# A change to a kernel

A Trainium2 kernel in Tile. Each change is traced through the code before it is run; then its result is given, and at the end why.

## The reference

~~~python
import math
import jax, jax.numpy as jnp
from jax import lax
import numpy as np
D_MODEL = 1024
BATCH = 1
SEQ = 2048
DEPTH = 1
GRID_W = 64
ROPE_THETA = 10000.0
Q_BLOCK = 128
EPS = 1e-6
MLA_HEADS = 8
Q_LORA = 384
KV_LORA = 256
MLA_NOPE = 64
MLA_ROPE = 32
MLA_V = 64
MLA_QK = MLA_NOPE + MLA_ROPE
GQA_HEADS = 8
GQA_KV_HEADS = 2
GQA_HD = 64
IN_SPLITS = (Q_LORA, KV_LORA, MLA_ROPE, GQA_HEADS * GQA_HD, GQA_KV_HEADS * GQA_HD, GQA_KV_HEADS * GQA_HD)
IN_WIDTH = sum(IN_SPLITS)
MLA_OUT = MLA_HEADS * MLA_V
GQA_OUT = GQA_HEADS * GQA_HD
MIX_WIDTH = MLA_OUT + GQA_OUT
D_FF = int(math.ceil((8 * D_MODEL / 3) / 256) * 256)
kernel_name = "hybrid_mla_gqa_axial_encoder_block"
def rmsnorm(x, g):
    xf = x.astype(jnp.float32)
    y = xf * lax.rsqrt(jnp.mean(xf * xf, axis=-1, keepdims=True) + EPS)
    return (y * g.astype(jnp.float32)).astype(x.dtype)
def axial_angles(rows, d_rot):
    d_ax = d_rot // 2
    inv = ROPE_THETA ** (-(jnp.arange(0, d_ax, 2, dtype=jnp.float32) / d_ax))
    row = jnp.repeat(jnp.arange(rows, dtype=jnp.float32), GRID_W)
    col = jnp.tile(jnp.arange(GRID_W, dtype=jnp.float32), rows)
    return row[:, None] * inv[None, :], col[:, None] * inv[None, :]
def rotate(x, ang):
    n = x.shape[-1] // 2
    c = jnp.cos(ang)[:, None, :].astype(x.dtype)
    s = jnp.sin(ang)[:, None, :].astype(x.dtype)
    x1, x2 = x[..., :n], x[..., n:]
    return jnp.concatenate([x1 * c - x2 * s, x1 * s + x2 * c], axis=-1)
def axial_rope(x, ang_r, ang_c):
    d_ax = x.shape[-1] // 2
    return jnp.concatenate([rotate(x[..., :d_ax], ang_r), rotate(x[..., d_ax:], ang_c)], axis=-1)
def blocked_attention(q, k, v, scale):
    B, S, H, D = q.shape
    Hk = k.shape[2]
    G = H // Hk
    Dv = v.shape[-1]
    nb = S // Q_BLOCK
    kf = k.astype(jnp.float32)
    vf = v.astype(jnp.float32)
    qb = q.reshape(B, nb, Q_BLOCK, Hk, G, D).transpose(1, 0, 3, 4, 2, 5)
    def one_block(qblk):
        s = jnp.einsum('bkgqd,bskd->bkgqs', qblk.astype(jnp.float32), kf) * scale
        p = jax.nn.softmax(s, axis=-1)
        return jnp.einsum('bkgqs,bskd->bkgqd', p, vf)
    o = lax.map(one_block, qb)
    o = o.transpose(1, 0, 4, 2, 3, 5).reshape(B, S, H * Dv)
    return o.astype(q.dtype)
def setup_inputs(seed: int = 0) -> dict:
    key = jax.random.key(seed)
    ks = jax.random.split(key, 20)
    L = DEPTH
    def w(k, shape, fan_in):
        return jax.random.normal(k, shape, jnp.float32) * (fan_in ** -0.5)
    def gain(k, n):
        return 1.0 + 0.02 * jax.random.normal(k, (L, n), jnp.float32)
    return {
        "x": jax.random.normal(ks[0], (BATCH, SEQ, D_MODEL), jnp.float32),
        "norm1_g": gain(ks[1], D_MODEL),
        "w_in": w(ks[2], (L, D_MODEL, IN_WIDTH), D_MODEL),
        "q_a_norm_g": gain(ks[3], Q_LORA),
        "w_q_b": w(ks[4], (L, Q_LORA, MLA_HEADS * MLA_QK), Q_LORA),
        "kv_a_norm_g": gain(ks[5], KV_LORA),
        "w_kv_b": w(ks[6], (L, KV_LORA, MLA_HEADS * (MLA_NOPE + MLA_V)), KV_LORA),
        "mla_q_norm_g": gain(ks[7], MLA_QK),
        "mla_k_norm_g": gain(ks[8], MLA_QK),
        "gqa_q_norm_g": gain(ks[9], GQA_HD),
        "gqa_k_norm_g": gain(ks[10], GQA_HD),
        "mla_out_norm_g": gain(ks[11], MLA_OUT),
        "gqa_out_norm_g": gain(ks[12], GQA_OUT),
        "w_o": w(ks[13], (L, MIX_WIDTH, D_MODEL), MIX_WIDTH),
        "norm2_g": gain(ks[14], D_MODEL),
        "w_gate": w(ks[15], (L, D_MODEL, D_FF), D_MODEL),
        "w_up": w(ks[16], (L, D_MODEL, D_FF), D_MODEL),
        "w_down": w(ks[17], (L, D_FF, D_MODEL), D_FF),
    }
def reference(x, norm1_g, w_in, q_a_norm_g, w_q_b, kv_a_norm_g, w_kv_b,
              mla_q_norm_g, mla_k_norm_g, gqa_q_norm_g, gqa_k_norm_g,
              mla_out_norm_g, gqa_out_norm_g, w_o, norm2_g, w_gate, w_up, w_down):
    B, S, _ = x.shape
    rows = S // GRID_W
    ang_r_mla, ang_c_mla = axial_angles(rows, MLA_ROPE)
    ang_r_gqa, ang_c_gqa = axial_angles(rows, GQA_HD)
    offsets = list(np.cumsum(IN_SPLITS)[:-1])
    for l in range(DEPTH):
        h = rmsnorm(x, norm1_g[l])
        p = h @ w_in[l]
        cq, ckv, kpe, gq, gk, gv = jnp.split(p, offsets, axis=-1)
        cq = rmsnorm(cq, q_a_norm_g[l])
        q_a = (cq @ w_q_b[l]).reshape(B, S, MLA_HEADS, MLA_QK)
        ckv = rmsnorm(ckv, kv_a_norm_g[l])
        kv = (ckv @ w_kv_b[l]).reshape(B, S, MLA_HEADS, MLA_NOPE + MLA_V)
        k_nope, v_a = kv[..., :MLA_NOPE], kv[..., MLA_NOPE:]
        k_pe = jnp.broadcast_to(kpe[:, :, None, :], (B, S, MLA_HEADS, MLA_ROPE))
        k_a = jnp.concatenate([k_nope, k_pe], axis=-1)
        q_a = rmsnorm(q_a, mla_q_norm_g[l])
        k_a = rmsnorm(k_a, mla_k_norm_g[l])
        q_a = jnp.concatenate([q_a[..., :MLA_NOPE], axial_rope(q_a[..., MLA_NOPE:], ang_r_mla, ang_c_mla)], axis=-1)
        k_a = jnp.concatenate([k_a[..., :MLA_NOPE], axial_rope(k_a[..., MLA_NOPE:], ang_r_mla, ang_c_mla)], axis=-1)
        o_a = blocked_attention(q_a, k_a, v_a, MLA_QK ** -0.5)
        q_b = rmsnorm(gq.reshape(B, S, GQA_HEADS, GQA_HD), gqa_q_norm_g[l])
        k_b = rmsnorm(gk.reshape(B, S, GQA_KV_HEADS, GQA_HD), gqa_k_norm_g[l])
        v_b = gv.reshape(B, S, GQA_KV_HEADS, GQA_HD)
        q_b = axial_rope(q_b, ang_r_gqa, ang_c_gqa)
        k_b = axial_rope(k_b, ang_r_gqa, ang_c_gqa)
        o_b = blocked_attention(q_b, k_b, v_b, GQA_HD ** -0.5)
        mixed = jnp.concatenate([rmsnorm(o_a, mla_out_norm_g[l]), rmsnorm(o_b, gqa_out_norm_g[l])], axis=-1)
        x = x + mixed @ w_o[l]
        h2 = rmsnorm(x, norm2_g[l])
        x = x + (jax.nn.silu(h2 @ w_gate[l]) * (h2 @ w_up[l])) @ w_down[l]
    return x
_drawn_inputs = setup_inputs
def setup_inputs(seed=0):
    import zlib
    import numpy as np
    out = dict(_drawn_inputs(seed))
    spreads = {}
    factors = {'q_a_norm_g': 5.767,
     'kv_a_norm_g': 2.945,
     'mla_q_norm_g': 5.577,
     'mla_k_norm_g': 4.836,
     'gqa_q_norm_g': 4.744,
     'gqa_k_norm_g': 4.756,
     'mla_out_norm_g': 5.149,
     'gqa_out_norm_g': 5.424,
     'norm2_g': 5.124}
    for name, (base, spread) in spreads.items():
        noise = np.random.default_rng([zlib.crc32(name.encode()), seed]).standard_normal(out[name].shape)
        drawn = base * np.exp(spread * noise) if base else spread * noise
        out[name] = __import__('jax').numpy.asarray(drawn.astype(out[name].dtype))
    for name, factor in factors.items():
        out[name] = (out[name] * factor).astype(out[name].dtype)
    return out
~~~

## The kernel

This version passes the check below. Parts that the changes do not touch are left out, as marked.

~~~python
import math
from contextlib import ExitStack
import numpy as np
import concourse.bass as bass
import concourse.tile as tile
from concourse import mybir
from concourse.masks import make_identity
from concourse._compat import with_exitstack
F32 = mybir.dt.float32
F32R = mybir.dt.float32r
BF16 = mybir.dt.bfloat16
AF = mybir.ActivationFunctionType
ALU = mybir.AluOpType
AX = mybir.AxisListType
PSUM = bass.MemoryType.PSUM
DRAM = bass.MemoryType.DRAM
P = 128
S = 2048
NT = S // P
D = 1024
KD = D // P
QL, KVL, ROPE, NOPE, QK, VD = 384, 256, 32, 64, 96, 64
H = 8
HD = 64
GKV = 2
FF = 2816
NF = FF // P
NP = NF // 2
EPS = 1e-6
GRID_W = 64
TAB = 2 * HD + 2 * ROPE
VW = 130
CH = 512
NCH = S // CH
def _bc(ap, axis, shape):
    return ap.unsqueeze(axis).to_broadcast(shape)
@with_exitstack
# ... lines 38 to 44 left out
):
# ... lines 46 to 49 left out
    w_gate, w_up, w_down = w_gate[0], w_up[0], w_down[0]
    dram = ctx.enter_context(tc.tile_pool(name="dram", bufs=1, space=DRAM))
    const = ctx.enter_context(tc.tile_pool(name="const", bufs=1))
    d_qh = dram.tile([H, QK, S], F32, name="d_qh")
    d_ql = dram.tile([H, QK, S], F32, name="d_ql")
    d_kh = dram.tile([H, QK, S], F32, name="d_kh")
    d_kl = dram.tile([H, QK, S], F32, name="d_kl")
    d_gqh = dram.tile([H, HD, S], F32, name="d_gqh")
    d_gql = dram.tile([H, HD, S], F32, name="d_gql")
    d_gkh = dram.tile([GKV, HD, S], F32, name="d_gkh")
    d_gkl = dram.tile([GKV, HD, S], F32, name="d_gkl")
    d_v = dram.tile([H + GKV, P, NT, VW], F32, name="d_v")
    d_one = dram.tile([1, S], F32, name="d_one")
    d_x1 = dram.tile([NT, P, D], F32, name="d_x1")
    d_h = dram.tile([NCH, P, KD, CH], F32, name="d_h")
    d_g = dram.tile([2, 4, NP, P, CH], F32, name="d_g")
    ident = const.tile([P, P], F32, name="ident")
# ... lines 67 to 69 left out
    BANKS = {"sc": 4, "mx": 2, "px": 1, "py": 1}
    TURN = ["sc", "mx", "px", "sc", "sc", "mx", "sc", "py"]
    turn = [0]
    def pst(tag=None):
        uid[0] += 1
        if "a" in pools:
            return pools["a"].tile([P, CH], F32, tag="pa", name=f"pa_{uid[0]}")
        if tag is None:
            tag = TURN[turn[0] % len(TURN)]
            turn[0] += 1
        return pools["b"].tile([P, CH], F32, tag=tag, name=f"{tag}_{uid[0]}", bufs=BANKS[tag])
    def store(dst, src):
        nc.sync.dma_start(dst, src.bitcast(F32))
    def fetch(dst, src):
        nc.sync.dma_start(dst.bitcast(F32), src)
    NG = 23
    C_QA, C_KVA, C_MO, C_GO, C_N2, C_Q, C_K, C_IN = 0, 3, 5, 9, 13, 21, 22, 23
    grow1 = const.tile([KD, P], F32, name="grow1")
    grow = const.tile([NG, P], F32, name="grow")
    gcol = const.tile([P, NG + KD], F32, name="gcol")
    grq = const.tile([P, ROPE], F32, name="grq")
    grk = const.tile([P, ROPE], F32, name="grk")
    ggq = const.tile([P, HD], F32, name="ggq")
    ggk = const.tile([P, HD], F32, name="ggk")
# ... lines 94 to 97 left out
    def load_gains():
        for g, c, n in ((q_a_norm_g, C_QA, 3), (kv_a_norm_g, C_KVA, 2), (mla_out_norm_g, C_MO, 4),
                        (gqa_out_norm_g, C_GO, 4), (norm2_g, C_N2, 8)):
            nc.sync.dma_start(grow[c:c + n, :], g.rearrange("o (k p) -> (o k) p", p=P))
        nc.sync.dma_start(grow[C_Q:C_Q + 1, 0:NOPE], mla_q_norm_g[:, 0:NOPE])
        nc.sync.dma_start(grow[C_K:C_K + 1, 0:NOPE], mla_k_norm_g[:, 0:NOPE])
        nc.sync.dma_start(grq, mla_q_norm_g[0, NOPE:QK].partition_broadcast(P))
        nc.sync.dma_start(grk, mla_k_norm_g[0, NOPE:QK].partition_broadcast(P))
    small = ctx.enter_context(tc.tile_pool(name="small", bufs=4))
    def rstd(dst, src, n):
        uid[0] += 1
        m = src.shape[-1]
        v = small.tile([P, 16], F32, tag="rv", name=f"rv_{uid[0]}")[:, 0:m]
        t = small.tile([P, 16], F32, tag="rt", name=f"rt_{uid[0]}")[:, 0:m]
        nc.vector.tensor_scalar(out=v, in0=src, scalar1=1.0 / n, scalar2=EPS,
                                op0=ALU.mult, op1=ALU.add)
        nc.scalar.activation(out=t, in_=v, func=AF.Sqrt)
        nc.vector.reciprocal(dst, t)
        nc.vector.tensor_tensor(out=v, in0=v, in1=dst, op=ALU.mult)
        nc.vector.scalar_tensor_tensor(out=t, in0=v, scalar=-0.5, in1=dst, op0=ALU.mult, op1=ALU.mult)
        nc.vector.scalar_tensor_tensor(out=dst, in0=t, scalar=1.5, in1=dst, op0=ALU.add, op1=ALU.mult)
    def split_w(hi, lo, raw, col):
        nc.scalar.activation(out=hi, in_=raw, func=AF.Copy, scale=gcol[:, col:col + 1])
        nc.vector.scalar_tensor_tensor(out=lo, in0=raw, scalar=gcol[:, col:col + 1], in1=hi,
                                       op0=ALU.mult, op1=ALU.subtract)
    def mm3(dst, ah, al, bh, bl, first, last):
        nc.tensor.matmul(dst, ah, bh, start=first, stop=False)
        nc.tensor.matmul(dst, ah, bl, start=False, stop=False)
        nc.tensor.matmul(dst, al, bh, start=False, stop=last)
    def transpose_split(hi, lo, src, n):
        for b0 in range(0, n, 4):
            m = min(4, n - b0)
            tp = pst()
            for j in range(m):
                nc.tensor.transpose(tp[:, j * P:(j + 1) * P], src[:, (b0 + j) * P:(b0 + j + 1) * P], ident)
            hv = hi[:, b0:b0 + m, :].rearrange("p a b -> p (a b)")
            lv = lo[:, b0:b0 + m, :].rearrange("p a b -> p (a b)")
            nc.scalar.copy(hv, tp[:, 0:m * P])
            nc.vector.tensor_tensor(out=lv, in0=tp[:, 0:m * P], in1=hv, op=ALU.subtract)
    a_in, a_rest, a_ps = ExitStack(), ExitStack(), ExitStack()
    awi = a_in.enter_context(tc.tile_pool(name="awi", bufs=1))
    aw = a_rest.enter_context(tc.tile_pool(name="aw", bufs=1, side="right"))
    a1 = a_rest.enter_context(tc.tile_pool(name="a1", bufs=1, side="right"))
    a2 = a_rest.enter_context(tc.tile_pool(name="a2", bufs=2, side="right"))
    pools["a"] = a_ps.enter_context(tc.tile_pool(name="pa", bufs=8, space=PSUM))
    def gain_cols(src, c, n):
        gps = pst()
        nc.tensor.transpose(gps[:, 0:n], src, ident[:n, :n])
        nc.vector.tensor_copy(gcol[:, c:c + n], gps[:, 0:n])
    WIN = 1440
    wih = [awi.tile([P, WIN], F32R, name=f"wih{k}") for k in range(KD)]
    wil = [awi.tile([P, WIN], F32R, name=f"wil{k}") for k in range(KD)]
    wqh = [aw.tile([P, H * QK], F32R, name=f"wqh{k}") for k in range(3)]
    wql = [aw.tile([P, H * QK], F32R, name=f"wql{k}") for k in range(3)]
    wkh = [aw.tile([P, H * P], F32R, name=f"wkh{k}") for k in range(2)]
    wkl = [aw.tile([P, H * P], F32R, name=f"wkl{k}") for k in range(2)]
    slots = (("stg", a2), ("qst0", a1), ("stg", a2), ("qst1", a1), ("kst0", a1), ("kst1", a1))
    slot = [0]
    def load_w(w, k, cuts, hi, lo, col):
        for c0, c1 in cuts:
            tag, pool = slots[slot[0] % len(slots)]
            slot[0] += 1
            raw = pool.tile([P, c1 - c0], F32, tag=tag, name=f"raw_{col}_{k}_{c0}")
            nc.sync.dma_start(raw, w[k * P:(k + 1) * P, c0:c1])
            split_w(hi[:, c0:c1], lo[:, c0:c1], raw, col)
    st = {}
    def a_load(t):
        d = st[t] = {}
        d["x"] = xt = a2.tile([P, D], F32, tag="x", name=f"x_{t}")
        nc.sync.dma_start(xt, x[t * P:(t + 1) * P, :])
    def a_tab(t):
        d = st[t]
        d["tab"] = tab = a2.tile([P, TAB], F32, tag="tab", name=f"tab_{t}")
        nc.sync.dma_start(tab, rope_tab[t * P:(t + 1) * P, :])
    def a_t1(t):
        d = st[t]
        d["ss"] = ss = a2.tile([P, 4], F32, tag="ss", name=f"ss_{t}", bufs=3)
        junk = a1.tile([P, D], F32, tag="junk", name=f"jx_{t}")
        nc.scalar.activation(out=junk, in_=d["x"], func=AF.Square, accum_out=ss[:, 0:1])
        d["xh"] = a1.tile([P, KD, P], F32R, tag="xh", name=f"xh_{t}")
        d["xl"] = a1.tile([P, KD, P], F32R, tag="xl", name=f"xl_{t}")
        transpose_split(d["xh"], d["xl"], d["x"], KD)
    P_GQA = (("pg", 672, 512), ("pv", 1184, 256))
    P_MLA = (("pc", 0, 384), ("pk", 384, 288))
    def a_p(t, chunks):
        d = st[t]
        ss = d["ss"]
        for nm, c0, n in chunks:
# ... lines 186 to 189 left out
            if nm == "pc":
                d["craw"] = craw = a2.tile([P, 672], F32, tag="craw", name=f"craw_{t}")
                nc.vector.tensor_copy(craw[:, 0:384], pt[:, 0:384])
                junk = a1.tile([P, D], F32, tag="junk", name=f"jc_{t}")
                nc.scalar.activation(out=junk[:, 0:QL], in_=pt[:, 0:QL], func=AF.Square,
                                     accum_out=ss[:, 1:2])
            elif nm == "pk":
                nc.vector.tensor_copy(craw[:, 384:672], pt[:, 0:288])
                junk = a1.tile([P, D], F32, tag="junk", name=f"jk_{t}")
# ... lines 199 to 202 left out
    def a_scal1(t):
        d = st[t]
        d["r"] = r = a2.tile([P, 8], F32, tag="r", name=f"r_{t}", bufs=3)
# ... lines 206 to 208 left out
        for nm, g in (("tq", ggq), ("tk", ggk)):
            d[nm] = tg = a2.tile([P, 2 * HD], F32, tag=nm, name=f"{nm}_{t}")
# ... lines 211 to 216 left out
    def a_scal2(t):
        d = st[t]
        ss, r = d["ss"], d["r"]
        nc.vector.tensor_scalar(out=r[:, 2:5], in0=ss[:, 1:4], scalar1=r[:, 1:2], scalar2=None,
                                op0=ALU.mult)
        rstd(r[:, 5:6], r[:, 2:3], QL)
        rstd(r[:, 6:7], r[:, 3:4], KVL)
        nc.vector.tensor_scalar(out=r[:, 5:7], in0=r[:, 5:7], scalar1=r[:, 0:1], scalar2=None,
                                op0=ALU.mult)
        d["r2"] = r2 = a2.tile([P, 2], F32, tag="r2", name=f"r2_{t}", bufs=3)
        nc.vector.tensor_tensor(out=r2, in0=r[:, 5:7], in1=r[:, 5:7], op=ALU.mult)
    def rope(dst, src, cc, sn, nh, dim, nm, eng=None):
        eng = eng or nc.gpsimd
        t1 = a1.tile([P, H, HD], F32, tag="t1", name=f"t1_{nm}")
        t2 = a1.tile([P, H, HD], F32, tag="t2", name=f"t2_{nm}")
        n = dim // 4
        shp = [P, nh, dim]
        eng.tensor_tensor(out=t1[:, 0:nh, 0:dim], in0=src, in1=_bc(cc, 1, shp), op=ALU.mult)
# ... lines 235 to 240 left out
        eng.tensor_tensor(out=dst, in0=t1[:, 0:nh, 0:dim], in1=t2[:, 0:nh, 0:dim], op=ALU.add)
    def head_sums(dst, src, nh, dim, nm):
        junk = a1.tile([P, D], F32, tag="junk", name=f"jh_{nm}")
        jv = junk[:, 0:nh * dim].rearrange("p (h d) -> p h d", d=dim)
        nc.scalar.activation(out=jv, in_=src, func=AF.Square)
        nc.vector.tensor_reduce(out=dst, in_=jv, axis=AX.X, op=ALU.add)
    def a_gqa(t, eng=None):
        d = st[t]
        r = d["r"]
        d["gqo"] = gqo = a1.tile([P, H, HD], F32, tag="gqo", name=f"gqo_{t}")
        d["gko"] = gko = a1.tile([P, GKV, HD], F32, tag="gko", name=f"gko_{t}")
        hs = a2.tile([P, H + GKV], F32, tag="hs", name=f"hs_{t}")
# ... lines 253 to 263 left out
        d["vst"] = vst = a2.tile([P, H + GKV, VW], F32R, tag="stg", name=f"vst_{t}")
# ... lines 265 to 271 left out
    def a_t3(t):
        d = st[t]
        d["ch"] = a1.tile([P, 5, P], F32R, tag="ch", name=f"ch_{t}")
        d["cl"] = a1.tile([P, 5, P], F32R, tag="cl", name=f"cl_{t}")
        transpose_split(d["ch"], d["cl"], d["craw"], 5)
    def a_qkv(t):
# ... lines 278 to 280 left out
        d["qo"] = qo = a1.tile([P, H, QK], F32, tag="qo", name=f"qo_{t}")
        d["ko"] = ko = a1.tile([P, H, QK], F32, tag="ko", name=f"ko_{t}")
        hs = a2.tile([P, 2, H], F32, tag="hm", name=f"hm_{t}")
        rn = a2.tile([P, 2, H], F32, tag="rn", name=f"rn_{t}")
        kp = a2.tile([P, 1, ROPE], F32, tag="kp", name=f"kp_{t}")
# ... lines 286 to 334 left out
    def a_t4m(t, which="qk"):
        d = st.pop(t) if which[-1] == "k" else st[t]
        tok = slice(t * P, (t + 1) * P)
        for nm, src, col, dh, dl in (("q", d["qo"], C_Q, d_qh, d_ql), ("k", d["ko"], C_K, d_kh, d_kl)):
            if nm not in which:
                continue
            hi = a1.tile([QK, H, P], F32R, tag=f"{nm}st0", name=f"{nm}sh_{t}")
            lo = a1.tile([QK, H, P], F32R, tag=f"{nm}st1", name=f"{nm}sl_{t}")
# ... lines 343 to 354 left out
    def a_t4g(t):
        d = st[t]
        tok = slice(t * P, (t + 1) * P)
        hi = a1.tile([P, 5, P], F32R, tag="gst0", name=f"gsh_{t}")
        lo = a1.tile([P, 5, P], F32R, tag="gst1", name=f"gsl_{t}")
# ... lines 360 to 386 left out
    one = a1.tile([1, D], F32, tag="junk", name="one")
# ... lines 388 to 420 left out
    op = c_stack.enter_context(tc.tile_pool(name="op", reuse_waits="tile", bufs=2))
    bs = b_stack.enter_context(tc.tile_pool(name="bs", reuse_waits="tile", bufs=2))
    UN = NT // 2
    QHB, QLB = 3, 2
    EXB, PHB, PLB = 3, 5, 6
    AHEAD = 24
    EARLY = 12
    HEADAT = 12
    GQA = dict(
        S=-1.6, E=-0.05, C=0.6, B=1.2, Cq=0.85, Bp=1.9, A=1.4, M=1.7, R=0.65, Sh=1.6, Sc=1.9, px=5.45,
        py=7.45, X=0.6, Y=0.75, Z=0.7, T=3.6, D=1.49,
# ... lines 432 to 434 left out
    MLA = dict(
        S=-1.75, E=-0.05, C=0.7, B=1.4, Cq=0.8, Bp=1.4, A=1.35, M=-4.1, R=0.5, Sh=1.6, Sc=1.2, px=5.9,
        py=7.35, X=1.0, Y=1.1, Z=0.75, T=3.85, D=2.1,
# ... lines 438 to 440 left out
    ORDER = list(range(H, 2 * H)) + list(range(H))
    CHUNKS = len(ORDER) * NCH
    TOTAL = CHUNKS * NT
    WOAT = (TOTAL - 60, TOTAL - 40, TOTAL + 2, TOTAL + 4)
    heads, shared, late, late_v = {}, {}, [], []
    def load_head(n):
# ... lines 447 to 449 left out
        if h < H:
            hd["kh"] = kh = op.tile([QK + 1, S], F32R, tag="op0", name=f"kh_{h}")
            hd["kl"] = kl = op.tile([QK, S], F32R, tag="op1", name=f"kl_{h}")
# ... lines 453 to 455 left out
        else:
# ... lines 457 to 461 left out
            else:
                hd["kk"] = kk = op.tile([P, S], F32R, tag="op0", name=f"kk_{h}")
                hd["k1"] = k1 = op.tile([HD + 1, S], F32R, tag="op1", name=f"k1_{h}")
# ... lines 465 to 475 left out
        if one is not None:
            fetch(one, d_one)
            hd["v"] = v = op.tile([P, NT, VW], F32R, tag="opv", name=f"v_{h}")
# ... lines 479 to 485 left out
    def load_q(u, lo):
        n, c = divmod(u, NCH)
        h = ORDER[n]
        cs = slice(c * CH, (c + 1) * CH)
        if lo:
            ql = bs.tile([QK, CH], F32R, tag="ql", name=f"ql_{u}", bufs=QLB)
# ... lines 492 to 496 left out
        else:
            qh = bs.tile([P, CH], F32R, tag="qh", name=f"qh_{u}", bufs=QHB)
# ... lines 499 to 506 left out
    def mla(u):
        return heads_mla[u // NCH]
    heads_mla = [h < H for h in ORDER]
    def pace(u):
        return MLA if mla(u) else GQA
    def row_sum(i):
        return i % UN in pace(i // UN)["sums"]
    def block(m):
        u, r = divmod(m, NT)
        return (u, r % 4, r // 4) if u == 0 else (u, r // 4, r % 4)
    def max_mm(m):
        u, qt, kc = block(m)
        hd = heads[u // NCH]
        if m % NT == 0:
            cms[u] = (bs.tile([P, 4, 4], F32, tag="cm", name=f"cm_{u}"),
                      bs.tile([P, 4], F32, tag="cx", name=f"cx_{u}"))
# ... lines 523 to 527 left out
            nc.tensor.matmul(pm, qh[0:QK, qt_], hd["kh"][0:QK, ks], start=True, stop=True)
        else:
            nc.tensor.matmul(pm, qh[:, qt_], hd["kk"][:, ks], start=True, stop=True)
    def max_reduce(m):
        u, qt, kc = block(m)
        cm, cx = cms[u]
        nc.vector.tensor_reduce(out=cm[:, qt, kc:kc + 1], in_=pms.pop(m), axis=AX.X, op=ALU.max)
        if kc == 3:
            nc.vector.tensor_reduce(out=cx[:, qt:qt + 1], in_=cm[:, qt, :], axis=AX.X, op=ALU.max)
    def shift_mm(u):
        pcs[u] = pc = pst("mx")
        nc.tensor.transpose(pc[0:4, 0:P], cms.pop(u)[1], ident)
    def shift_row(u):
        cr = bs.tile([4, P], F32R, tag="cr", name=f"cr_{u}")
        nc.scalar.activation(out=cr, in_=pcs.pop(u)[0:4, 0:P], func=AF.Copy, scale=-1.0)
        dst = qs[u, 0][QK:QK + 1, :] if mla(u) else qs[u, 1][HD:HD + 1, :]
        nc.scalar.dma_start(dst.bitcast(F32).rearrange("o (a b) -> o a b", a=4), cr.bitcast(F32))
# ... lines 545 to 551 left out
            nc.tensor.matmul(ps, hd["kh"][0:QK, ks], ql, start=True, stop=False)
            nc.tensor.matmul(ps, hd["kl"][:, ks], qh[0:QK, :], start=False, stop=False)
            nc.tensor.matmul(ps, hd["kh"][:, ks], qh[0:QK + 1, :], start=False, stop=True)
# ... lines 555 to 557 left out
    def expo(g):
        i, e = divmod(g, 2)
        out = scs[g]
        if row_sum(i):
            if e == 0:
                exs[i] = bw.tile([P, 2, CH], F32, tag="ex", name=f"ex_{i}", bufs=EXB)
            out = exs[i][:, e]
        nc.scalar.activation(out=out, in_=scs.pop(g) if row_sum(i) else out, func=AF.Exp,
                             scale=(QK if mla(g // NT) else HD) ** -0.5)
    def part(tiles, tag, i, bufs):
        if i not in tiles:
            tiles[i] = bw.tile([P, 2, CH], F32R, tag=tag, name=f"{tag}_{i}", bufs=bufs)
        return tiles[i]
    def high(g):
        i, e = divmod(g, 2)
        nc.scalar.copy(part(phs, "ph", i, PHB)[:, e], scs[g])
    def low(g):
        i, e = divmod(g, 2)
        nc.vector.tensor_tensor(out=part(pls, "pl", i, PLB)[:, e], in0=scs.pop(g), in1=phs[i][:, e],
                                op=ALU.subtract)
    def high_unit(i):
        nc.scalar.copy(part(phs, "ph", i, PHB), exs[i])
    def low_unit(i):
        nc.gpsimd.tensor_tensor(out=part(pls, "pl", i, PLB), in0=exs.pop(i), in1=phs[i], op=ALU.subtract)
    def add(i):
# ... lines 583 to 589 left out
        else:
            acc = bw.tile([P, 2, CH], F32, tag="acc", name=f"acc_{u}")
# ... lines 592 to 596 left out
    def pv_high(g):
        u, kt = divmod(g, NT)
        if kt == 0:
            pxs[u] = pst("px")
        v = heads[u // NCH]["v"]
        nc.tensor.matmul(pxs[u], v[:, kt, 0:P], phs[g // 2][:, g % 2], start=kt == 0, stop=kt == NT - 1)
    def pv_low(g):
        u, kt = divmod(g, NT)
        i, e = divmod(g, 2)
        if kt == 0:
            pys[u] = pst("py")
        v, py = heads[u // NCH]["v"], pys[u][0:VD + 1, :]
        if row_sum(i):
            nc.tensor.matmul(py, tail1, phs[i][:, e], start=False, stop=False)
        nc.tensor.matmul(py, v[:, kt, VD:P + 1], pls[i][:, e], start=kt == 0, stop=kt == NT - 1)
        if e == 1:
            phs.pop(i)
            pls.pop(i)
    def out_copy(u):
        nc.scalar.copy(xs_[u % 2][0:VD, :], pxs[u][VD:P, :])
    def out_x(u):
        xs = xs_[u % 2]
        nc.vector.tensor_tensor(out=xs[0:VD, :], in0=pxs.pop(u)[0:VD, :], in1=xs[0:VD, :], op=ALU.add)
    def out_y(u):
        o65s[u] = o65 = bw.tile([VD + 1, CH], F32, tag="o65", name=f"o65_{u}")
        nc.vector.tensor_tensor(out=o65, in0=pys.pop(u)[0:VD + 1, :], in1=xs_[u % 2], op=ALU.add)
    def out_mm(u):
        o65 = o65s.pop(u)
        acc = accs.pop(u)[0]
        pts[u] = pt = pst("mx")
        pv = pt.rearrange("p (a b) -> p a b", b=P)
        for j in range(4):
            js = slice(j * P, (j + 1) * P)
            nc.tensor.transpose(pv[:, j, 0:VD + 1], o65[:, js], ident[0:VD + 1, 0:VD + 1])
            nc.tensor.matmul(pv[:, j, VD + 2:VD + 3], acc[:, 0, js], ones, start=True, stop=True)
    def out_div(u):
        n, c = divmod(u, NCH)
        col = heads[n]["col"]
        pv = pts.pop(u).rearrange("p (a b) -> p a b", b=P)
        rd = bw.tile([P, 4, 1], F32, tag="rd", name=f"rd_{u}")
        nc.vector.tensor_copy(rd, pv[:, :, VD + 2:VD + 3])
        nc.vector.tensor_tensor(out=rd, in0=pv[:, :, VD:VD + 1], in1=rd, op=ALU.add)
        nc.vector.reciprocal(rd, rd)
        nc.vector.tensor_tensor(out=o_sb[c][:, :, col:col + VD], in0=pv[:, :, 0:VD],
                                in1=rd.to_broadcast([P, 4, VD]), op=ALU.mult)
    wo = []
    raws = {}
    def load_wo(k):
        raws[k] = raw = (bw if k < 4 else cw).tile([P, D], F32, tag="ex" if k < 4 else "raw", name=f"wr_{k}",
                                                   bufs=EXB if k < 4 else 3)
        nc.sync.dma_start(raw, w_o[k * P:(k + 1) * P, :])
    def split_wo(k):
        wt = (op if k < 4 else gp).tile([P, 2, D], F32R, tag=f"op{k % 2}", name=f"wo_{k}")
        wo.append(wt)
        split_w(wt[:, 0], wt[:, 1], raws.pop(k), C_MO + k)
    cst = {}
    def c_mix(t):
        d = cst[t] = {}
        ms = op.tile([P, 2, KD, P], F32R, tag="opv", name=f"ms_{t}")
        d["mh"], d["ml"] = ms[:, 0], ms[:, 1]
        transpose_split(d["mh"], d["ml"], o_sb[t // 4][:, t % 4, :], KD)
# ... lines 658 to 666 left out
    for dst, src in late + late_v:
# ... lines 668 to 674 left out
    pools["b"] = ctx.enter_context(tc.tile_pool(name="pb", reuse_waits="tile", bufs=1, space=PSUM))
    a_t4m(t)
    a_rest.close()
    os_ = ctx.enter_context(tc.tile_pool(name="os", reuse_waits="tile", bufs=4, side="right"))
    o_sb = [os_.tile([P, 4, D], F32, tag="o", name=f"o_{c}") for c in range(NCH)]
    b0 = b_stack.enter_context(tc.tile_pool(name="b0", reuse_waits="tile", bufs=1))
    bw = b_stack.enter_context(tc.tile_pool(name="bw", reuse_waits="tile", bufs=2))
    ones = b0.tile([P, 1], F32, name="ones")
    nc.gpsimd.memset(ones, 1.0)
    tail1 = b0.tile([P, VD + 1], F32R, name="tail1")
    nc.gpsimd.memset(tail1[:, 0:VD].bitcast(F32), 0.0)
    nc.gpsimd.memset(tail1[:, VD:VD + 1].bitcast(F32), 1.0)
    xs_ = [b0.tile([VD + 1, CH], F32, name=f"xs{i}") for i in range(2)]
# ... lines 688 to 690 left out
    def at(key, fn, *args):
        key = max(key, latest.get(fn, key))
        latest[fn] = key
        ops.append((key, len(ops), fn, args))
        return key
# ... lines 696 to 738 left out
        for _, _, fn, args in ops:
# ... lines 740 to 742 left out
    gp = c_stack.enter_context(tc.tile_pool(name="gp", reuse_waits="tile", bufs=2))
    fw = ctx.enter_context(tc.tile_pool(name="fw", reuse_waits="tile", bufs=2, side="right"))
    cw = c_stack.enter_context(tc.tile_pool(name="cw", reuse_waits="tile", bufs=2))
    for k in range(4, KD):
        load_wo(k)
        split_wo(k)
    with tc.tile_pool(name="c1", reuse_waits="tile", bufs=1) as c1:
        gn2 = c1.tile([P, D], F32, name="gn2")
        nc.sync.dma_start(gn2, norm2_g[0].partition_broadcast(P))
        def c_stat(t):
            d = cst[t]
            o = o_sb[t // 4][:, t % 4, :]
            d["ss"] = ss = c1.tile([P, 4], F32, tag="css", name=f"css_{t}", bufs=4)
            junk = c1.tile([P, CH], F32, tag="cj", name=f"cj_{t}")
            for g in range(2):
                nc.scalar.activation(out=junk, in_=o[:, g * CH:(g + 1) * CH], func=AF.Square,
                                     accum_out=ss[:, g:g + 1])
            rstd(ss[:, 0:2], ss[:, 0:2], CH)
            d["x1"] = c1.tile([P, D], F32, tag="x1", name=f"x1_{t}", bufs=2)
            nc.sync.dma_start(d["x1"], x[t * P:(t + 1) * P, :])
        def c_proj(t):
            d = cst[t]
            x1, ss = d["x1"], d["ss"]
            for g in range(2):
                for n in range(2):
                    cs = slice(n * CH, (n + 1) * CH)
                    pt = pst()
                    for k in range(4 * g, 4 * g + 4):
                        mm3(pt, d["mh"][:, k, :], d["ml"][:, k, :], wo[k][:, 0, cs], wo[k][:, 1, cs],
                            k == 4 * g, k == 4 * g + 3)
                    nc.vector.scalar_tensor_tensor(out=x1[:, cs], in0=pt, scalar=ss[:, g:g + 1], in1=x1[:, cs],
                                                   op0=ALU.mult, op1=ALU.add)
            nc.sync.dma_start(d_x1[t], x1)
            h2 = o_sb[t // 4][:, t % 4, :]
            nc.scalar.activation(out=h2, in_=x1, func=AF.Square, accum_out=ss[:, 2:3])
            rstd(ss[:, 3:4], ss[:, 2:3], D)
            nc.vector.scalar_tensor_tensor(out=h2, in0=x1, scalar=ss[:, 3:4], in1=gn2,
                                           op0=ALU.mult, op1=ALU.mult)
            d["h2"] = h2
        def c_h2(t):
            d = cst.pop(t)
            hs = c1.tile([P, KD, P], F32, tag="hs", name=f"hs_{t}", bufs=2)
            for b0 in (0, 4):
                tp = pst()
                for j in range(4):
                    nc.tensor.transpose(tp[:, j * P:(j + 1) * P], d["h2"][:, (b0 + j) * P:(b0 + j + 1) * P], ident)
                nc.scalar.copy(hs[:, b0:b0 + 4, :].rearrange("p a b -> p (a b)"), tp)
            b, o = divmod(t * P, CH)
            nc.sync.dma_start(d_h[b, :, :, o:o + P], hs)
        c_stat(0)
        for t in range(NT):
# ... lines 794 to 797 left out
            if t > 0:
                c_h2(t - 1)
        c_h2(NT - 1)
    c_stack.close()
    SEVEN = {
        1: (((0, 1), (3, 1)), ((0, 1), (3, 1)), ((0, 1), (3, 1))),
        2: (((2, 1), (3, 1)), ((0, 1),), ((2, 1), (3, -1))),
        3: (((0, 1),), ((1, 1), (3, -1)), ((1, 1), (3, 1))),
        4: (((3, 1),), ((2, 1), (0, -1)), ((0, 1), (2, 1))),
        5: (((0, 1), (1, 1)), ((3, 1),), ((0, -1), (1, 1))),
        6: (((2, 1), (0, -1)), ((0, 1), (1, 1)), ((3, 1),)),
        7: (((1, 1), (3, -1)), ((2, 1), (3, 1)), ((0, 1),)),
    }
    HK = KD // 2
    def operand(hi, lo, terms, get, nm):
        src = get(terms[0][0])
        if len(terms) == 2:
            acc = fw.tile([P, CH], F32, tag="as", name=f"as_{nm}")
            av = acc if len(src.shape) == 2 else acc.rearrange("p (a b) -> p a b", b=src.shape[-1])
            nc.gpsimd.tensor_tensor(out=av, in0=src, in1=get(terms[1][0]),
                                    op=ALU.add if terms[1][1] > 0 else ALU.subtract)
            src = av
        nc.scalar.copy(hi, src)
        nc.vector.tensor_tensor(out=lo, in0=src, in1=hi, op=ALU.subtract)
    def small_operand(shape, terms, get, nm):
        hi = fw.tile(shape, F32R, tag="ah", name=f"ah_{nm}", bufs=5)
        lo = fw.tile(shape, F32R, tag="al", name=f"al_{nm}", bufs=5)
        operand(hi, lo, terms, get, nm)
        return hi, lo
    ORDER7 = (2, 5, 3, 4, 1, 6, 7)
    with tc.tile_pool(name="gu", reuse_waits="tile", bufs=1) as gu:
        hraw, bop = {}, {}
        def load_h(T):
            for kh in range(2):
                hraw[T, kh] = hr = os_.tile([P, HK, 2, CH], F32, tag="o", name=f"hr_{T}_{kh}")
                for th in range(2):
                    nc.sync.dma_start(hr[:, :, th, :], d_h[2 * T + th, :, kh * HK:(kh + 1) * HK, :])
        def tokens_operand(T, i):
            if T == 0:
                if i in ORDER7[5:]:
                    b = os_.tile([P, 2, HK, CH], F32R, tag="o", name=f"b{i}")
                    bop[i] = b[:, 0], b[:, 1]
                else:
                    bop[i] = tuple(gu.tile([P, HK, CH], F32R, name=f"b{i}{e}") for e in "hl")
            hi, lo = bop[i]
            for q in range(HK):
                operand(hi[:, q, :], lo[:, q, :], SEVEN[i][1],
                        lambda blk: hraw[T, blk // 2][:, q, blk % 2, :], f"b{T}_{i}_{q}")
        raws, cs = {}, {}
        def load_gu(j, nm, T):
            w = w_gate if nm == "g" else w_up
            raws[nm] = raw = fw.tile([P, 2, KD, P], F32, tag="raw", name=f"r{nm}_{T}_{j}")
            for fh in range(2):
                f = j + fh * NP
                nc.sync.dma_start(raw[:, fh], w[:, f * P:(f + 1) * P].rearrange("(k p) c -> p k c", p=P))
        def product(T, j, nm, i):
            raw = raws[nm]
            ah, al = small_operand([P, HK, P], SEVEN[i][0],
                                   lambda blk: raw[:, blk // 2, (blk % 2) * HK:(blk % 2 + 1) * HK, :],
                                   f"{nm}{T}_{j}_{i}")
            bh, bl = bop[i]
            pt = pst()
            for q in range(HK):
                mm3(pt, ah[:, q, :], al[:, q, :], bh[:, q, :], bl[:, q, :], q == 0, q == HK - 1)
            for blk, sign in SEVEN[i][2]:
                c = cs.get((nm, blk))
                if c is None:
                    cs[nm, blk] = c = gu.tile([P, CH], F32, tag="c", name=f"c{nm}_{T}_{j}_{blk}", bufs=12)
                    nc.scalar.activation(out=c, in_=pt, func=AF.Copy, scale=float(sign))
                else:
                    nc.vector.tensor_tensor(out=c, in0=c, in1=pt, op=ALU.add if sign > 0 else ALU.subtract)
        def finish(T, j):
            for blk in (1, 2, 3, 0):
                g, u = cs.pop(("g", blk)), cs.pop(("u", blk))
                nc.scalar.activation(out=g, in_=g, func=AF.Silu)
                nc.gpsimd.tensor_tensor(out=u, in0=u, in1=g, op=ALU.mult)
                nc.sync.dma_start(d_g[T, blk, j], u)
        load_h(0)
        for T in range(2):
            for j in range(NP):
                first, last = j == 0, j == NP - 1
                for nm in "gu":
                    load_gu(j, nm, T)
                if first or last:
                    for i in ORDER7:
                        if first and T == 0:
                            tokens_operand(0, i)
                        for nm in "gu":
                            product(T, j, nm, i)
                        if last and T == 0:
                            if i == ORDER7[0]:
                                load_h(1)
                            tokens_operand(1, i)
                else:
                    for nm in "gu":
                        for i in ORDER7:
                            product(T, j, nm, i)
                finish(T, j)
    with tc.tile_pool(name="dg", reuse_waits="tile", bufs=NP) as dg:
        for T in range(2):
            xc = [os_.tile([P, 4, D], F32, tag="o", name=f"xc_{T}_{th}") for th in range(2)]
            for th in range(2):
                for j in range(4):
                    nc.sync.dma_start(xc[th][:, j, :], d_x1[8 * T + 4 * th + j])
            gb = {}
            def g_block(blk, k):
                if (blk, k) not in gb:
                    gb[blk, k] = g = dg.tile([P, CH], F32, tag=f"g{blk}", name=f"g_{T}_{blk}_{k}")
                    nc.sync.dma_start(g, d_g[T, (0, 2, 1, 3)[blk], k])
                return gb[blk, k]
            order = (3, 5, 2, 6, 7, 1, 4) if T == 0 else (3, 5, 2, 4, 1, 6, 7)
            left = {blk: sum(blk == b for i in order for b, _ in SEVEN[i][2]) for blk in range(4)}
            for i in order:
                acc = [pst() for _ in range(4)]
                for k in range(NP):
                    wd = {}
                    def w_block(blk):
                        fh, dh = divmod(blk, 2)
                        wd[blk] = w = dg.tile([P, CH], F32, tag="rawd", name=f"wd_{T}_{i}_{k}_{blk}", bufs=6)
                        f = k + fh * NP
                        nc.sync.dma_start(w, w_down[f * P:(f + 1) * P, dh * CH:(dh + 1) * CH])
                        return w
                    bh, bl = small_operand([P, CH], SEVEN[i][1], w_block, f"w{T}_{i}_{k}")
                    ah, al = small_operand([P, CH], SEVEN[i][0], lambda blk: g_block(blk, k), f"t{T}_{i}_{k}")
# ... lines 922 to 933 left out
def _rope_table():
    def angles(d_rot):
        d_ax = d_rot // 2
        inv = np.float32(10000.0) ** (-(np.arange(0, d_ax, 2, dtype=np.float32) / np.float32(d_ax)))
        rows = S // GRID_W
        row = np.repeat(np.arange(rows, dtype=np.float32), GRID_W)
        col = np.tile(np.arange(GRID_W, dtype=np.float32), rows)
        return [row[:, None] * inv[None, :], col[:, None] * inv[None, :]]
    parts = []
# ... lines 943 to 948 left out
    return np.ascontiguousarray(np.concatenate(parts, axis=1).astype(np.float32))
_INS = ["x", "norm1_g", "w_in", "q_a_norm_g", "w_q_b", "kv_a_norm_g", "w_kv_b",
        "mla_q_norm_g", "mla_k_norm_g", "gqa_q_norm_g", "gqa_k_norm_g",
        "mla_out_norm_g", "gqa_out_norm_g", "w_o", "norm2_g", "w_gate", "w_up", "w_down"]
_OUTS = [((1, S, D), "float32")]
def kernel(**inputs):
# ... lines 955 to 959 left out
    for name, a in feeds:
        arrays[f"in_{name}_dram"] = a
        args.append(nc.dram_tensor(f"in_{name}_dram", a.shape, mybir.dt.from_np(a.dtype), kind="ExternalInput").ap())
    for i, (shape, dtype) in enumerate(_OUTS):
        dt = mybir.dt.from_np(np.dtype(dtype))
        args.append(nc.dram_tensor(f"out_{i}_dram", shape, dt, kind="ExternalOutput").ap())
# ... lines 966 to 970 left out
~~~

## The check

Each version is built for the chip and then run in the instruction-level simulator with its race detector on. The run must end, and the outputs must be finite and agree with the reference within bounds. A version can fail by a data race, a semaphore race, a deadlock, NaN or inf, wrong values, a read of memory that it has not written, or a refusal by the build. The simulator fills memory that was never written with NaN and refuses most reads of bytes that still belong to an earlier tile. Tile gives a tile its slot at its first write; tiles of one tag take their slots in the order in which the code first writes them, while other ready work may be reordered; a deadlock over slots is found when the kernel is built. The race detector takes semaphore waits and drains, with what follows from them, as order. Queue order serves between TensorE's matmuls and transposes, except in the row-tile case below; on another engine it does not order a compute instruction's write after an earlier compute instruction's read, whatever the distance. It also counts as data races, when nothing orders them, two engines on one PSUM bank and 32-partition quadrant, reads included; two matmuls from different row tiles of one tiling mode into one bank and quadrant; and two Pool instructions in which different Q7 cores both read or both write the same 16 partitions, the cores being counted from each operand's start partition. A wait on an engine's compute instruction covers its earlier compute instructions. Most reads of SBUF or PSUM bytes last written under another tensor's name are refused, padding included.

## Change 1, to the kernel above

~~~diff
--- before.py
+++ after.py
@@ -62,7 +62,9 @@
     d_one = dram.tile([1, S], F32, name="d_one")
     d_x1 = dram.tile([NT, P, D], F32, name="d_x1")
     d_h = dram.tile([NCH, P, KD, CH], F32, name="d_h")
-    d_g = dram.tile([2, 4, NP, P, CH], F32, name="d_g")
+    d_s = dram.tile([2, 7, P, KD // 2, CH], F32, name="d_s")
+    d_a = dram.tile([2, 7, NP, P, CH], F32, name="d_a")
+    d_w = dram.tile([7, NP, P, CH], F32, name="d_w")
     ident = const.tile([P, P], F32, name="ident")
     make_identity(nc, ident)
     uid = [0]
@@ -741,6 +743,35 @@
     c_mix(0)
     b_stack.close()
     gp = c_stack.enter_context(tc.tile_pool(name="gp", reuse_waits="tile", bufs=2))
+    SEVEN = {
+        1: (((0, 1), (3, 1)), ((0, 1), (3, 1)), ((0, 1), (3, 1))),
+        2: (((2, 1), (3, 1)), ((0, 1),), ((2, 1), (3, -1))),
+        3: (((0, 1),), ((1, 1), (3, -1)), ((1, 1), (3, 1))),
+        4: (((3, 1),), ((2, 1), (0, -1)), ((0, 1), (2, 1))),
+        5: (((0, 1), (1, 1)), ((3, 1),), ((0, -1), (1, 1))),
+        6: (((2, 1), (0, -1)), ((0, 1), (1, 1)), ((3, 1),)),
+        7: (((1, 1), (3, -1)), ((2, 1), (3, 1)), ((0, 1),)),
+    }
+    HK = KD // 2
+    ORDER7 = (2, 5, 3, 4, 1, 6, 7)
+    SUMS = [i for i in ORDER7 if len(SEVEN[i][1]) == 2]
+    def block_sum(eng, out, terms, get):
+        eng.tensor_tensor(out=out, in0=get(terms[0][0]), in1=get(terms[1][0]),
+                          op=ALU.add if terms[1][1] > 0 else ALU.subtract)
+    def split(hi, lo, src):
+        nc.scalar.copy(hi, src)
+        nc.vector.tensor_tensor(out=lo, in0=src, in1=hi, op=ALU.subtract)
+    hraw = {}
+    def load_h(T):
+        for kh in range(2):
+            hraw[T, kh] = hr = os_.tile([P, HK, 2, CH], F32, tag="o", name=f"hr_{T}_{kh}")
+            for th in range(2):
+                nc.sync.dma_start(hr[:, :, th, :], d_h[2 * T + th, :, kh * HK:(kh + 1) * HK, :])
+    def token_sum(T, i):
+        for q in range(HK):
+            acc = fw.tile([P, CH], F32, tag="as", name=f"as_{T}_{i}_{q}")
+            block_sum(nc.gpsimd, acc, SEVEN[i][1], lambda blk: hraw[T, blk // 2][:, q, blk % 2, :])
+            nc.sync.dma_start(d_s[T, i - 1, :, q, :], acc)
     fw = ctx.enter_context(tc.tile_pool(name="fw", reuse_waits="tile", bufs=2, side="right"))
     cw = c_stack.enter_context(tc.tile_pool(name="cw", reuse_waits="tile", bufs=2))
     for k in range(4, KD):
@@ -781,7 +812,7 @@
             d["h2"] = h2
         def c_h2(t):
             d = cst.pop(t)
-            hs = c1.tile([P, KD, P], F32, tag="hs", name=f"hs_{t}", bufs=2)
+            hs = fw.tile([P, KD, P], F32, tag="hs", name=f"hs_{t}", bufs=1)
             for b0 in (0, 4):
                 tp = pst()
                 for j in range(4):
@@ -797,41 +828,13 @@
             c_proj(t)
             if t > 0:
                 c_h2(t - 1)
-        c_h2(NT - 1)
+            if t == NT // 2:
+                load_h(0)
+            elif t > NT // 2 and t - NT // 2 - 1 < len(SUMS):
+                token_sum(0, SUMS[t - NT // 2 - 1])
     c_stack.close()
-    SEVEN = {
-        1: (((0, 1), (3, 1)), ((0, 1), (3, 1)), ((0, 1), (3, 1))),
-        2: (((2, 1), (3, 1)), ((0, 1),), ((2, 1), (3, -1))),
-        3: (((0, 1),), ((1, 1), (3, -1)), ((1, 1), (3, 1))),
-        4: (((3, 1),), ((2, 1), (0, -1)), ((0, 1), (2, 1))),
-        5: (((0, 1), (1, 1)), ((3, 1),), ((0, -1), (1, 1))),
-        6: (((2, 1), (0, -1)), ((0, 1), (1, 1)), ((3, 1),)),
-        7: (((1, 1), (3, -1)), ((2, 1), (3, 1)), ((0, 1),)),
-    }
-    HK = KD // 2
-    def operand(hi, lo, terms, get, nm):
-        src = get(terms[0][0])
-        if len(terms) == 2:
-            acc = fw.tile([P, CH], F32, tag="as", name=f"as_{nm}")
-            av = acc if len(src.shape) == 2 else acc.rearrange("p (a b) -> p a b", b=src.shape[-1])
-            nc.gpsimd.tensor_tensor(out=av, in0=src, in1=get(terms[1][0]),
-                                    op=ALU.add if terms[1][1] > 0 else ALU.subtract)
-            src = av
-        nc.scalar.copy(hi, src)
-        nc.vector.tensor_tensor(out=lo, in0=src, in1=hi, op=ALU.subtract)
-    def small_operand(shape, terms, get, nm):
-        hi = fw.tile(shape, F32R, tag="ah", name=f"ah_{nm}", bufs=5)
-        lo = fw.tile(shape, F32R, tag="al", name=f"al_{nm}", bufs=5)
-        operand(hi, lo, terms, get, nm)
-        return hi, lo
-    ORDER7 = (2, 5, 3, 4, 1, 6, 7)
     with tc.tile_pool(name="gu", reuse_waits="tile", bufs=1) as gu:
-        hraw, bop = {}, {}
-        def load_h(T):
-            for kh in range(2):
-                hraw[T, kh] = hr = os_.tile([P, HK, 2, CH], F32, tag="o", name=f"hr_{T}_{kh}")
-                for th in range(2):
-                    nc.sync.dma_start(hr[:, :, th, :], d_h[2 * T + th, :, kh * HK:(kh + 1) * HK, :])
+        bop, raws, cs = {}, {}, {}
         def tokens_operand(T, i):
             if T == 0:
                 if i in ORDER7[5:]:
@@ -840,10 +843,14 @@
                 else:
                     bop[i] = tuple(gu.tile([P, HK, CH], F32R, name=f"b{i}{e}") for e in "hl")
             hi, lo = bop[i]
+            st_ = os_.tile([P, HK, CH], F32, tag="o", name=f"hs_{T}_{i}")
+            if i in SUMS:
+                nc.sync.dma_start(st_, d_s[T, i - 1])
+            else:
+                kh, th = divmod(SEVEN[i][1][0][0], 2)
+                nc.sync.dma_start(st_, d_h[2 * T + th, :, kh * HK:(kh + 1) * HK, :])
             for q in range(HK):
-                operand(hi[:, q, :], lo[:, q, :], SEVEN[i][1],
-                        lambda blk: hraw[T, blk // 2][:, q, blk % 2, :], f"b{T}_{i}_{q}")
-        raws, cs = {}, {}
+                split(hi[:, q, :], lo[:, q, :], st_[:, q, :])
         def load_gu(j, nm, T):
             w = w_gate if nm == "g" else w_up
             raws[nm] = raw = fw.tile([P, 2, KD, P], F32, tag="raw", name=f"r{nm}_{T}_{j}")
@@ -851,10 +858,16 @@
                 f = j + fh * NP
                 nc.sync.dma_start(raw[:, fh], w[:, f * P:(f + 1) * P].rearrange("(k p) c -> p k c", p=P))
         def product(T, j, nm, i):
-            raw = raws[nm]
-            ah, al = small_operand([P, HK, P], SEVEN[i][0],
-                                   lambda blk: raw[:, blk // 2, (blk % 2) * HK:(blk % 2 + 1) * HK, :],
-                                   f"{nm}{T}_{j}_{i}")
+            raw, terms = raws[nm], SEVEN[i][0]
+            def block(blk):
+                return raw[:, blk // 2, (blk % 2) * HK:(blk % 2 + 1) * HK, :]
+            ah = fw.tile([P, HK, P], F32R, tag="ah", name=f"ah_{nm}{T}_{j}_{i}", bufs=5)
+            al = fw.tile([P, HK, P], F32R, tag="al", name=f"al_{nm}{T}_{j}_{i}", bufs=5)
+            src = block(terms[0][0])
+            if len(terms) == 2:
+                src = fw.tile([P, HK, P], F32, tag="as", name=f"as_{nm}{T}_{j}_{i}")
+                block_sum(nc.gpsimd if nm == "g" else nc.vector, src, terms, block)
+            split(ah, al, src)
             bh, bl = bop[i]
             pt = pst()
             for q in range(HK):
@@ -862,17 +875,33 @@
             for blk, sign in SEVEN[i][2]:
                 c = cs.get((nm, blk))
                 if c is None:
-                    cs[nm, blk] = c = gu.tile([P, CH], F32, tag="c", name=f"c{nm}_{T}_{j}_{blk}", bufs=12)
+                    cs[nm, blk] = c = gu.tile([P, CH], F32, tag="c", name=f"c{nm}_{T}_{j}_{blk}", bufs=14)
                     nc.scalar.activation(out=c, in_=pt, func=AF.Copy, scale=float(sign))
                 else:
                     nc.vector.tensor_tensor(out=c, in0=c, in1=pt, op=ALU.add if sign > 0 else ALU.subtract)
         def finish(T, j):
+            act = {}
             for blk in (1, 2, 3, 0):
                 g, u = cs.pop(("g", blk)), cs.pop(("u", blk))
                 nc.scalar.activation(out=g, in_=g, func=AF.Silu)
-                nc.gpsimd.tensor_tensor(out=u, in0=u, in1=g, op=ALU.mult)
-                nc.sync.dma_start(d_g[T, blk, j], u)
-        load_h(0)
+                nc.vector.tensor_tensor(out=u, in0=u, in1=g, op=ALU.mult)
+                act[(0, 2, 1, 3)[blk]] = u
+            for i in (5, 2, 6, 7, 1, 3, 4):
+                terms = SEVEN[i][0]
+                acc = act[terms[0][0]]
+                if len(terms) == 2:
+                    acc = gu.tile([P, CH], F32, tag="c", name=f"ga_{T}_{j}_{i}", bufs=14)
+                    block_sum(nc.vector, acc, terms, lambda blk: act[blk])
+                nc.sync.dma_start(d_a[T, i - 1, j], acc)
+        def down_sums(k):
+            wv = os_.tile([P, 4, CH], F32, tag="o", name=f"wv_{k}")
+            for fh in range(2):
+                f = k + fh * NP
+                nc.sync.dma_start(wv[:, 2 * fh:2 * fh + 2, :].rearrange("p a b -> p (a b)"), w_down[f * P:(f + 1) * P, :])
+            for i in SUMS:
+                acc = fw.tile([P, CH], F32, tag="as", name=f"ws_{k}_{i}")
+                block_sum(nc.gpsimd, acc, SEVEN[i][1], lambda blk: wv[:, blk, :])
+                nc.sync.dma_start(d_w[i - 1, k], acc)
         for T in range(2):
             for j in range(NP):
                 first, last = j == 0, j == NP - 1
@@ -885,40 +914,47 @@
                         for nm in "gu":
                             product(T, j, nm, i)
                         if last and T == 0:
-                            if i == ORDER7[0]:
-                                load_h(1)
                             tokens_operand(1, i)
+                    if first and T == 0:
+                        c_h2(NT - 1)
                 else:
-                    for nm in "gu":
-                        for i in ORDER7:
-                            product(T, j, nm, i)
+                    if T == 0 and j == 1:
+                        load_h(1)
+                    for n, i in enumerate(ORDER7):
+                        product(T, j, "g", i)
+                        if T == 0 and j == 1 and i in SUMS:
+                            token_sum(1, i)
+                    if j > 1 and 9 * T + j - 2 < NP:
+                        down_sums(9 * T + j - 2 - T)
+                    for i in ORDER7:
+                        product(T, j, "u", i)
                 finish(T, j)
-    with tc.tile_pool(name="dg", reuse_waits="tile", bufs=NP) as dg:
+    with tc.tile_pool(name="dg", reuse_waits="tile", bufs=6) as dg:
         for T in range(2):
             xc = [os_.tile([P, 4, D], F32, tag="o", name=f"xc_{T}_{th}") for th in range(2)]
             for th in range(2):
                 for j in range(4):
                     nc.sync.dma_start(xc[th][:, j, :], d_x1[8 * T + 4 * th + j])
-            gb = {}
-            def g_block(blk, k):
-                if (blk, k) not in gb:
-                    gb[blk, k] = g = dg.tile([P, CH], F32, tag=f"g{blk}", name=f"g_{T}_{blk}_{k}")
-                    nc.sync.dma_start(g, d_g[T, (0, 2, 1, 3)[blk], k])
-                return gb[blk, k]
-            order = (3, 5, 2, 6, 7, 1, 4) if T == 0 else (3, 5, 2, 4, 1, 6, 7)
-            left = {blk: sum(blk == b for i in order for b, _ in SEVEN[i][2]) for blk in range(4)}
-            for i in order:
+            left = {blk: sum(blk == b for i in ORDER7 for b, _ in SEVEN[i][2]) for blk in range(4)}
+            for i in ORDER7:
                 acc = [pst() for _ in range(4)]
                 for k in range(NP):
-                    wd = {}
-                    def w_block(blk):
-                        fh, dh = divmod(blk, 2)
-                        wd[blk] = w = dg.tile([P, CH], F32, tag="rawd", name=f"wd_{T}_{i}_{k}_{blk}", bufs=6)
-                        f = k + fh * NP
-                        nc.sync.dma_start(w, w_down[f * P:(f + 1) * P, dh * CH:(dh + 1) * CH])
-                        return w
-                    bh, bl = small_operand([P, CH], SEVEN[i][1], w_block, f"w{T}_{i}_{k}")
-                    ah, al = small_operand([P, CH], SEVEN[i][0], lambda blk: g_block(blk, k), f"t{T}_{i}_{k}")
+                    parts = []
+                    for e in "wt":
+                        raw = dg.tile([P, CH], F32, tag=f"raw{e}", name=f"r{e}_{T}_{i}_{k}")
+                        if e == "t":
+                            nc.sync.dma_start(raw, d_a[T, i - 1, k])
+                        elif i in SUMS:
+                            nc.sync.dma_start(raw, d_w[i - 1, k])
+                        else:
+                            fh, dh = divmod(SEVEN[i][1][0][0], 2)
+                            f = k + fh * NP
+                            nc.sync.dma_start(raw, w_down[f * P:(f + 1) * P, dh * CH:(dh + 1) * CH])
+                        hi = dg.tile([P, CH], F32R, tag=f"{e}h", name=f"{e}h_{T}_{i}_{k}")
+                        lo = dg.tile([P, CH], F32R, tag=f"{e}l", name=f"{e}l_{T}_{i}_{k}")
+                        split(hi, lo, raw)
+                        parts += [hi, lo]
+                    bh, bl, ah, al = parts
                     for j in range(4):
                         js = slice(j * P, (j + 1) * P)
                         mm3(acc[j], ah[:, js], al[:, js], bh, bl, k == 0, k == NP - 1)
~~~

### Trace

**1. Hunks.**
- DRAM: `d_g` is replaced by `d_s` [2,7,P,4,CH], `d_a` [2,7,NP,P,CH] and `d_w` [7,NP,P,CH].
- `SEVEN`, `HK`, `ORDER7` and `load_h` (tag "o") move up. New: `SUMS`, `block_sum`, `split`, `token_sum` (tag "as", writes `d_s`).
- `c_h2`: `hs` moves from `c1` (2 bufs) to `fw` (1 buf).
- C loop: `load_h(0)` at t=8, `token_sum(0, ·)` after it. `c_h2(NT-1)` leaves; `operand` and `small_operand` go.
- `tokens_operand`: stages through `st_` (tag "o") from `d_s` or `d_h`.
- `product`: inline sum (Pool for "g", VectorE for "u"); tag "c" grows from 12 to 14.
- `finish`: holds `act`, adds `ga` tiles in "c", writes `d_a`.
- `down_sums`: `wv` in "o", writes `d_w`.
- Main loop: `c_h2(15)` after j=0, `load_h(1)` and `token_sum(1, ·)` at j=1, `down_sums` call.
- Down phase: `dg` has 6 bufs; reads `d_a`, `d_w`, `w_down`.

**2. SUMS.** `SEVEN[i][1]` has two terms for i = 3, 4, 1, 6, 7 and one term for 2, 5. So `SUMS = [3,4,1,6,7]`.

**3. Which k does `down_sums` cover?** The guard is `j > 1 and 9*T + j - 2 < NP` with NP=11, the argument is `9*T + j - 2 - T`, and the call is only in the `else` branch (j = 1..9).
- T=0: j=2 gives k=0, j=5 gives k=3, j=9 gives k=7. j=10 is `last` and takes the other branch. Covered: 0..7.
- T=1: the guard is `7 + j < 11`, so j = 2, 3. The argument `6 + j` gives k = 8, 9. At j=4 the guard reads 11 < 11, false.
- k=10 is never passed, so `d_w[i-1, 10]` has no writer; `down_sums` holds the only store to `d_w`.
- The down phase runs `for k in range(NP)` with `nc.sync.dma_start(raw, d_w[i - 1, k])` for i in SUMS. For T=0, i=2 and 5 read `w_down`; i=3, k=10 reads `d_w[2, 10]`.

That read is of never-written DRAM on every schedule.

**4. What follows from that read?** The check states that never-written memory is filled with NaN, and that refusal applies to bytes of an earlier tile or bytes last written under another name. `d_w` is its own tile in a `bufs=1` DRAM pool, with no earlier owner in the printed lines. The DMA therefore carries NaN into `raw`, `split` passes it to `hi` and `lo`, and `mm3(acc[j], ah, al, bh, bl, ...)` spreads it over all 512 columns. The symptom is either a stop at the unwritten read or NaN further on. The Trainium skill does not say which the simulator reports for DRAM.

**5. Does tag "o" (4 slots of 16 KiB) deadlock before that? C loop.** `o_0..o_3` hold all four slots. `o_c` is last read by `c_h2(4c+3)`. At t=8, `c_h2(7)` is traced before `load_h(0)`, so `o_0` and `o_1` are free for `hr_0_0` and `hr_0_1`. They read `d_h[0]` and `d_h[1]`, written by `c_h2(0..7)` through `nc.sync.dma_start(d_h[b, :, :, o:o + P], hs)`. `token_sum` runs at t=9..13 for indices 0..4, which releases both `hr` tiles. `o_2` frees after `c_h2(11)` at t=12. `o_3` stays until the delayed `c_h2(15)`, so three slots are free on leaving the loop.

**6. Tag "o" at T=0, j=0.**
- i = 2, 5, 3, 4, 1: one `st_` each (8 KiB), released after its four `split`s.
- i=6: `b6` is first written by `split`, after the DMA into `st_`. Live: `o_3`, `st_6`, `b6` = 3.
- i=7: `st_7` needs a slot: `o_3`, `b6`, `st_7` plus the released `st_6`. Then `b7` takes the slot of `st_6`, whose readers precede it. Live: 4 of 4.
- `c_h2(15)` frees `o_3`. It needs `hs` (last read by the DMA of `c_h2(14)`) and two `pst()` banks, and no "o" slot.

The peak equals the limit, and no tile waits on a later one.

**7. Tag "o" afterwards.** `b6` and `b7` persist, leaving two slots. At j=1 `load_h(1)` takes both and reads `d_h[2]`, `d_h[3]`, with the last quarter written by `c_h2(15)`, traced earlier. The five `token_sum(1, i)` calls in the same j release them. `wv_0` at j=2 follows. At j=10 each `st_` uses a free slot; its `split` rewrites `bop[i]` after the products of that i, which Tile orders as write after read on the tile. `xc` needs two slots in the down phase, and they are available.

**8. Does `c_h2(15)` touch a closed pool?** It pops `cst[15]` and uses only `d["h2"]` (in `os_`), `fw`, `ident` and `pst`. Those pools are on `ctx`. `fw` is defined after `token_sum` but before its first call at t=9.

**9. Tag "c", 14 slots.** One j holds 8 tiles. In `finish`, the four `g` tiles release after the multiply; the four `u` tiles stay. `SEVEN[i][0]` has two terms for 5, 2, 6, 7, 1, giving five `ga` tiles; i = 3, 4 store `act[0]` and `act[3]` directly. Peak with nothing released is 13, and all readers are traced before the next j. All 7 indices are written for each T and j, so `d_a` is complete.

**10. `d_s` coverage and values.** Both T write q = 0..3 for all five SUMS before `tokens_operand` reads them. The single-term case uses `divmod(blk, 2)` = (kh, th), matching `hraw[T, blk//2][..., blk%2]`. The map (0,2,1,3) is its own inverse, so `act[map[blk]] = u` equals the old `d_g[T, map[blk]]` read. `wv[:, 2*fh + dh]` matches the old `w_block`; the rearranged slice is 1024 contiguous columns against a D-wide row.

**11. Operands and neighbours.** The Pool sums use SBUF only, all from partition 0, so each core stays on its own 16 partitions. VectorE inputs start in the same quadrant. `lo` and `hi` are written by the compute engines. All new DMAs are F32 to F32 on the sync queue, so none casts. Tag "as" has 2 slots of 2 KiB, each released by a DMA or `split` traced right after it. The removed blocks had no explicit waits.

**12. SBUF space, per partition, in KiB.**
- `fw`: raw 16, as 4, ah 10, al 10, hs 4 = 44.
- Gate/up phase: `os_` 64 + `fw` 44 + `gu` (10×8 + 14×2 = 108) = 216 if each b tile is 8 KiB. [P,4,512] fp32 is 8 KiB, and five i values × 2 give 80, so 216 stands.
- The passing code by the same sum has 64 + 40 + 104 = 208 plus `const` and `small`, about 2.5.
- The Trainium skill, page "SBUF — State Buffer", gives 224 active and about 208 usable with the scratch reserved. The passing total of about 210.5 already exceeds 208, so that build has a higher limit than 208; its `kernel` lines are left out.
- In bytes, new: 221184 + const (512 + 512 + 512 + 128×3 + 256×2 = 2432) + small (8×64 = 512) = 224128, against 229376 active. About 5 KiB remain, less any unseen constants.
- C phase: `c1` loses 8, `fw` gains 4. Down phase: `dg` is 6×6×2 = 72, down from 100.

The 8 KiB growth fits under 224 KiB, but the true limit is not printed, so a refusal remains possible.

**13. Forecast.** The slot counts of steps 5 to 7 close without a cycle. Refusal for space would come first but is only possible. The missing `down_sums(10)` is certain: `d_w[2, 10]` is read unwritten. The version is expected to fail there, as a read of never-written memory, with NaN the close alternative label.

Verdict before the run: it reads memory that it has not written, or goes out of bounds (chance of passing: 2 in 100).

### Result

The version produced NaN or inf.

~~~text
NonfiniteError: d_w_74 has 65536 nan elements, 100%
~~~

## Trying a fix

Step 3 found it: `down_sums` never receives k=10. The message names `d_w_74` and 65536 NaN elements, which is 128 × 512, one whole unwritten block. The call must pass 0 to 10 once each, so its stride over T must be eight in guard and argument.

~~~diff
--- before.py
+++ after.py
@@ -925,6 +925,6 @@
                         if T == 0 and j == 1 and i in SUMS:
                             token_sum(1, i)
-                    if j > 1 and 9 * T + j - 2 < NP:
-                        down_sums(9 * T + j - 2 - T)
+                    if j > 1 and 8 * T + j - 2 < NP:
+                        down_sums(8 * T + j - 2)
                     for i in ORDER7:
                         product(T, j, "u", i)
~~~

T=0 with j=2..9 still gives 0..7, and T=1 with j=2, 3, 4 now gives 8, 9, 10, so every `d_w` block is written before the down phase. The added call uses one "o" slot beside `b6` and `b7`, as its neighbours do, and adds no space. The run stopped at the unwritten block, so later wrong values in the down phase could still be hidden, but the index maps agree. Chance of passing: 91 in 100.

The patched version passed the check.

The run confirms that the unwritten block is gone and that no later fault fails the check; the patched version was not run on a chip. The patch cures the fault and gives up no overlap. "every `d_w` block is written" is false: `d_w[1]` and `d_w[4]` stay unwritten, and unread.

## Why change 1 failed

The deciding rule comes from the check: the simulator fills never-written memory with NaN, and a version fails by NaN. A guard that stops the writer of a scratch tensor before the reader's last index leaves such memory. Before the change, `w_block` loaded `w_down`, an input, directly at each k, so no coverage was needed.

The code settles the chip case (not run): stale DRAM bytes would enter `mm3` as `bh` and `bl`, in place of the `w_down` sums, and corrupt the output.

The trace in hindsight. Step 3 decided it, and its count holds. The result settles step 4's doubt: the unwritten DRAM read surfaces as `NonfiniteError`, so step 13's first label, "as a read of never-written memory", was the wrong symptom and its "close alternative label" the right one. The message names the DRAM tensor itself, so the NaN was reported at that read and not after the path through `raw`, `split` and `mm3`. Step 12's "about 2.5" is low, since 2432 + 512 bytes is about 2.9 KiB. The limit in that step rested on left-out `kernel` lines. The build accepted the kernel, which closes the space doubt and bears out steps 5 to 7 and 9: no deadlock over slots. The patched version differs in two lines, of which only the guard changes a value, since `9 * T + j - 2 - T` already equals `8 * T + j - 2`; its pass shows no second fault.

To carry over. When a change precomputes into a DRAM scratch tensor from a guarded call inside another loop, list the indices that the guard and argument actually produce, allowing for branches that skip the call. Compare that list with the range the reader loops over.
